# Two-layer transformer trunk with three attention kinds, cross attention and an MLP

A Trainium2 kernel in Tile, and a series of changes to it. Each change is traced through the code, then its result is given.

The kernel keeps eight hidden-state tiles in SBUF and runs two layers of mixer, cross attention and MLP over 512 tokens. The fp32 operands of projections and attention are split into a high and a low part, and `mm3` adds three TensorE products per tile into a PSUM bank. `weights` streams weight pieces through four `raw` and four `w` slots, with the high part copied on ScalarE and the low part subtracted on VectorE or GpSimd. `pipeline` runs attention units while `Filler` slips projection steps between them, and `tick` counts those steps to release delayed callbacks such as norms and table transposes. The framework derives semaphores and slot waits from the traced tile accesses, and `in_order` adds ordering edges among TensorE instructions.

## The inputs

The reference program's inputs, by name, type and shape:

~~~text
x: float32 [1, 512, 1024]
mem: float32 [1, 256, 1024]
positions: int32 [1, 512]
attn_norm: float32 [2, 1024]
w_in: float32 [2, 1024, 2336]
mla_q_norm: float32 [2, 256]
mla_w_uq: float32 [2, 256, 576]
mla_kv_norm: float32 [2, 128]
mla_w_ukv: float32 [2, 128, 768]
diff_lambda_q1: float32 [2, 32]
diff_lambda_k1: float32 [2, 32]
diff_lambda_q2: float32 [2, 32]
diff_lambda_k2: float32 [2, 32]
diff_sub_norm: float32 [2, 64]
w_out: float32 [2, 1024, 1024]
cross_norm: float32 [2, 1024]
mem_norm: float32 [2, 1024]
cross_wq: float32 [2, 1024, 1024]
cross_wkv: float32 [2, 1024, 2048]
cross_wo: float32 [2, 1024, 1024]
mlp_norm: float32 [2, 1024]
mlp_w1: float32 [2, 1024, 4096]
mlp_w2: float32 [2, 4096, 1024]
final_norm: float32 [1024]
~~~

## The kernel

This version passes the check below. Parts that the changes do not touch are left out, as marked.

~~~python
import math
import numpy as np
import concourse.bass as bass
import concourse.tile as tile
from concourse import mybir
from concourse.masks import make_identity
F32 = mybir.dt.float32
F32R = mybir.dt.float32r
I32 = mybir.dt.int32
AF = mybir.ActivationFunctionType
ALU = mybir.AluOpType
P = 128
D = 1024
KT = 8
S = 512
NQ = 4
MEM = 256
L = 2
MLA_H = 6
DIFF_H = 6
MOBA_H = 4
EPS = 1e-6
MASK = -1e30
FAR = -2.56e32
TOP = 3.0e38
N_ALIBI = DIFF_H + MOBA_H
SLOPES = [float(np.float32(2.0 ** (-8.0 * (h + 1) / N_ALIBI))) for h in range(N_ALIBI)]
KEY_COL = [0, 512, 896, 1152, 1280]
# ... lines 29 to 34 left out
MAGIC = 12582912.0
class Filler:
    def __init__(self):
        self.todo = []
        self.over = {None}
    def add(self, name, steps, after=None):
        self.todo.append((name, steps, after))
    def step(self):
        try:
            return next(self.todo[0][1])
        except StopIteration:
            self.todo.pop(0)
            return 0
    def run(self, time):
        busy = False
        while self.todo and self.todo[0][2] in self.over and time > 0:
            time -= self.step()
            busy = True
        return busy
    def drain(self, name=None):
        while any(n == name for n, _, _ in self.todo) if name else self.todo:
            assert self.todo[0][2] in self.over
            self.step()
class Norm:
    def __init__(self):
        self.waiting = []
    def then(self, call):
        if self.waiting is None:
            call()
        else:
            self.waiting.append(call)
class Trunk:
    def __init__(self, nc, tc, pools, a, out):
        self.nc, self.tc, self.a, self.out = nc, tc, a, out
        self.const, self.sb, self.ps = pools
        self.n = 0
        self.label = "x"
        self.wcount = 0
        self.last_pe = None
        self.hooks = []
        self.fast_sums = False
    def name(self, s):
        self.n += 1
        return f"{s}_{self.label}_{self.n}"
    def pair(self, tag):
        return self.sb.tile([P, 2, S], F32R, tag=tag, name=self.name(tag), bufs=self.bufs[tag])
    def tmp(self):
        return self.sb.tile([P, S], F32, tag="tmp", name=self.name("tmp"), bufs=self.bufs["tmp"])
    def small(self, w):
        tag = "small" if w <= 8 else "tmp"
        w0 = 8 if w <= 8 else S
        return self.sb.tile([P, w0], F32, tag=tag, name=self.name("small"), bufs=self.bufs[tag])[:, :w]
    def psum(self, tag):
        return self.ps.tile([P, S], F32, tag=tag, name=self.name(tag), bufs=self.pbufs[tag])
    def split(self, hi, lo, x, gain=None):
        nc = self.nc
        if gain is None:
            nc.scalar.copy(hi, x)
            nc.vector.tensor_tensor(lo, x, hi.bitcast(F32), ALU.subtract)
        else:
            nc.scalar.activation(hi, x, AF.Copy, scale=gain)
            nc.vector.scalar_tensor_tensor(lo, x, gain, hi.bitcast(F32), ALU.mult, ALU.subtract)
    def weights(self, src):
        nc = self.nc
        n = src.shape[1]
        with self.tc.high_priority(offset=self.whp):
            raw = self.sb.tile([P, S], F32, tag="raw", name=self.name("raw"), bufs=self.bufs["raw"])[:, :n]
            nc.sync.dma_start(raw, src)
            w = self.pair("w")[:, :, :n]
            nc.scalar.copy(w[:, 0, :], raw)
            self.wcount += 1
            eng = nc.gpsimd if self.pool_lo(self.wcount) else nc.vector
            eng.tensor_tensor(w[:, 1, :], raw, w[:, 0, :].bitcast(F32), ALU.subtract)
        return w
    def pool_lo(self, n):
        return n % 2 == 0
    def in_order(self, ins, hold=True):
        if self.last_pe is not None and (hold and self.level >= 1 or self.level == 2):
            self.tc.add_manual_dep(ins.ins, self.last_pe,
                                   mybir.DependencyInfo(mybir.DependencyClass.NoSync, mybir.DependencyReason.DATA),
                                   reason="program order")
        self.last_pe = ins.ins.name
    def mm(self, out, lhs, rhs, start, stop, hold=True):
        self.in_order(self.nc.tensor.matmul(out, lhs, rhs, start=start, stop=stop), hold)
    def transpose(self, out, x):
        self.in_order(self.nc.tensor.transpose(out, x, self.ident))
    def mm3(self, out, lhs, rhs, first, last):
        mm = self.mm
        mm(out, lhs[0], rhs[0], start=first, stop=False, hold=False)
        mm(out, lhs[0], rhs[1], start=False, stop=False, hold=False)
        mm(out, lhs[1], rhs[0], start=False, stop=last, hold=False)
    def proj_steps(self, src, x, n=S, order=range(KT)):
        o = self.psum("mm")
        ws = {}
        for j, k in enumerate(order):
            if k // 4 not in ws:
                g = k // 4
                ws[g] = self.weights(src[:, g * S:(g + 1) * S])
            w = ws[k // 4]
            ks = slice(k % 4 * P, (k % 4 + 1) * P)
            self.mm3(o[:, :n], (w[:, 0, ks], w[:, 1, ks]), x(k), j == 0, j == KT - 1)
            self.tick(n / S)
            yield 3 * n / 2.4
        return o
    def proj(self, src, x, n=S, order=range(KT)):
        return self.run_all(self.proj_steps(src, x, n, order))
    def after(self, ticks, call):
        self.hooks.append([ticks, call])
    def tick(self, n=1):
        for h in self.hooks:
            h[0] -= n
        while any(h[0] <= 0 for h in self.hooks):
            h = next(h for h in self.hooks if h[0] <= 0)
            self.hooks.remove(h)
            h[1]()
    def flush(self):
        while self.hooks:
            self.tick(min(h[0] for h in self.hooks))
    @staticmethod
    def run_all(steps):
        while True:
            try:
                next(steps)
            except StopIteration as e:
                return e.value
    def rsqrt(self, out, x, cols):
        nc = self.nc
        y = self.small(cols)
        nc.gpsimd.tensor_tensor(y, x, self.mhalf[:, :cols], ALU.pow)
        z = self.small(cols)
        nc.vector.tensor_tensor(z, y, y, ALU.mult)
        nc.vector.tensor_tensor(z, z, x, ALU.mult)
        nc.vector.tensor_scalar(z, z, -0.5, 1.5, ALU.mult, ALU.add)
        nc.vector.tensor_tensor(out, y, z, ALU.mult)
    def column_sums(self, sq, ones, ntok, w):
        o = self.psum("t")
        for j in range(ntok):
            self.mm(o[:, j * w:(j + 1) * w], sq[:, j * P:(j + 1) * P], ones, True, True)
        return o
    def row_bcast(self, col, ntok, heads=1, tag="t"):
        o = self.psum(tag)
        if heads > 1:
            w = self.tmp()
            g = ntok * heads
            self.nc.vector.tensor_copy(w.rearrange("p (g d) -> p g d", g=g),
                                       col[:, :g].unsqueeze(2).to_broadcast([P, g, P // heads]))
        for j in range(ntok):
            if heads == 1:
                src = col[:, j:j + 1].to_broadcast([P, P])
            else:
                src = w[:, j * P:(j + 1) * P]
            self.transpose(o[:, j * P:(j + 1) * P], src)
        return o
    def rms_cols(self, sq, ntok, width, bufs):
        ms = self.column_sums(sq, self.ones2, ntok, 2)
        v = self.small(NQ)
        self.nc.vector.tensor_scalar(v[:, :ntok], ms[:, :2 * ntok:2], 1.0 / width, EPS, ALU.mult, ALU.add)
        r = self.sb.tile([P, NQ], F32, tag=f"rcol{bufs}", name=self.name("rcol"), bufs=bufs)
        self.rsqrt(r[:, :ntok], v[:, :ntok], ntok)
        return r
    def norm(self, sq, ntok, bufs):
        n = Norm()
        def columns():
            n.col = self.rms_cols(sq, ntok, D, bufs)
            self.after(self.chain, rows)
        def rows():
            b = self.row_bcast(n.col, ntok)
            w = ntok * P
            n.rows = self.sb.tile([P, w], F32, tag=f"rows{bufs}", name=self.name("rows"), bufs=bufs)
            self.nc.scalar.copy(n.rows, b[:, :w])
            for call in n.waiting:
                call()
            n.waiting = None
        self.after(3, columns)
        return n
    def sum_squares_start(self):
        self.sq = None
    def sum_squares_add(self, x, last):
        nc = self.nc
        s = self.tmp()
        n = x.shape[1]
        nc.scalar.activation(s[:, :n], x, AF.Square)
        if self.sq is not None:
            eng = nc.vector if last or self.fast_sums else nc.gpsimd
            eng.tensor_tensor(s[:, :n], s[:, :n], self.sq[:, :n], ALU.add)
        self.sq = s
    def norm_input(self, k, gain, tag="A"):
        p = self.pair(tag)
        x = self.h[k]
        self.split(p[:, 0, :], p[:, 1, :], x, gain[:, k:k + 1])
        self.sum_squares_add(x, k == KT - 1)
        return p
    def setup(self):
        nc, a, const = self.nc, self.a, self.const
        self.h = []
        for k in range(KT):
            t = const.tile([P, S], F32, name=f"h{k}")
            nc.scalar.dma_start(t, a["xT"][k])
            self.h.append(t)
        self.ident = const.tile([P, P], F32, name="ident")
        make_identity(nc, self.ident)
        self.ones2 = const.tile([P, 2], F32, name="ones2")
        nc.vector.memset(self.ones2, 1.0)
        self.halves = const.tile([P, 2], F32, name="halves")
        nc.vector.memset(self.halves, 0.0)
        nc.vector.memset(self.halves[0:64, 0:1], 1.0)
        nc.vector.memset(self.halves[64:128, 1:2], 1.0)
        self.mhalf = const.tile([P, 8], F32, name="mhalf")
        nc.vector.memset(self.mhalf, -0.5)
        self.gains = {}
        for name, w in (("g_attn", L * KT), ("g_q", L * 2), ("g_kv", L), ("g_sub", L), ("g_cross", L * KT),
                        ("g_mem", L * KT), ("g_mlp", L * KT), ("g_final", KT)):
            t = const.tile([P, w], F32, name=name)
            nc.gpsimd.dma_start(t, a[name])
            self.gains[name] = t
        for l in range(L):
            li = 0.8 - 0.6 * math.exp(-0.3 * l)
            g = self.gains["g_sub"][:, l:l + 1]
            nc.vector.tensor_scalar_mul(g, g, 1.0 - li)
        self.qscale = const.tile([P, 5], F32, name="qscale")
        for t in range(5):
            for e in range(2):
                h = 2 * t + e
                d = 32 if t < 3 else 64
                nc.vector.memset(self.qscale[64 * e:64 * e + 64, t:t + 1], d ** -0.5 / SLOPES[h])
    def setup_lambda(self):
# ... lines 261 to 270 left out
        self.neg_lam = const.tile([P, L], F32, name="neg_lam")
# ... lines 272 to 276 left out
    def setup_rotary(self):
        nc, const = self.nc, self.const
        pc = self.pos_col = const.tile([P, NQ], I32, name="pos_col")
        nc.gpsimd.dma_start(pc, self.a["pos_col"])
        inv = const.tile([P, 16], F32, name="inv")
        for j in range(16):
            nc.gpsimd.memset(inv[:, j:j + 1], INV[j])
        pf = const.tile([P, NQ], F32, name="pos_f")
# ... lines 285 to 296 left out
        for c in (PI2_1, PI2_2, PI2_3):
            for part in (high, low):
                r2 = self.small(64)
                nc.vector.scalar_tensor_tensor(r2, part, -c, r, ALU.mult, ALU.add)
                r = r2
        again = self.small(64)
        nc.vector.tensor_scalar(again, r, 1.0 / (2 * math.pi), MAGIC, ALU.mult, ALU.add)
        nc.vector.tensor_scalar_sub(again, again, MAGIC)
        for c in (PI2_1, PI2_2, PI2_3):
            r2 = self.small(64)
            nc.vector.scalar_tensor_tensor(r2, again, -c, r, ALU.mult, ALU.add)
            r = r2
        rc = self.small(64)
        nc.vector.tensor_scalar(rc, r, math.pi, -math.pi, ALU.min, ALU.max)
        sin, cos, ab = self.small(64), self.small(64), self.small(64)
        nc.scalar.activation(sin, rc, AF.Sin)
        nc.vector.scalar_tensor_tensor(ab, rc, -1.0, rc, ALU.mult, ALU.min)
        nc.vector.tensor_scalar_add(ab, ab, math.pi / 2)
        nc.scalar.activation(cos, ab, AF.Sin)
        nsin = self.small(64)
        nc.vector.tensor_scalar_mul(nsin, sin, -1.0)
        def v(t):
            return t.rearrange("p (i f) -> p i f", f=16)
        def table(name, groups, scale):
            t = self.tmp().rearrange("p (i c) -> p i c", c=P)
            for j, src in enumerate(groups):
                dst = t[:, :, 16 * j:16 * j + 16]
                if src is None:
                    nc.vector.memset(dst, scale)
                else:
                    nc.vector.tensor_scalar_mul(dst, v(src), scale)
            def turn():
                o = self.psum("t")
                for i in range(NQ):
                    self.transpose(o[:, i * P:(i + 1) * P], t[:, i, :])
                nc.scalar.copy(res, o)
            res = const.tile([P, S], F32, name=name)
            self.after(12, turn)
            return res
        rope = [cos, cos, nsin, sin]
        one = [None] * 4
        sc = 96.0 ** -0.5
        self.tab_q = table("tab_q", one + rope, sc)
        self.tab_k = table("tab_k", [nsin, sin, nsin, sin, cos, cos, cos, cos], 1.0)
    def setup_distances(self):
        nc, a, const = self.nc, self.a, self.const
        pc = self.pos_col
        tri = const.tile([P, S], F32, name="causal")
        nc.gpsimd.memset(tri, 0.0)
        nc.gpsimd.affine_select(tri[:, S - P:], tri[:, S - P:], [[-1, P]], ALU.is_ge, MASK, base=0,
                                channel_multiplier=1)
        self.causal = tri
        pr = self.sb.tile([P, S], I32, tag="tmp", name="pos_row", bufs=self.bufs["tmp"])
        nc.gpsimd.dma_start(pr, a["pos_row"].to_broadcast([P, S]))
        parts = []
        for src, w, kind in ((pr, S, "row"), (pc, NQ, "col")):
            got = []
            for op, arg in ((ALU.arith_shift_right, 12), (ALU.bitwise_and, 4095)):
                if kind == "row":
                    i = self.sb.tile([P, S], I32, tag="tmp", name=self.name("pi"), bufs=self.bufs["tmp"])
                    f = self.tmp()
                else:
                    i = const.tile([P, NQ], I32, name=self.name("pi"))
                    f = const.tile([P, NQ], F32, name=self.name("pf"))
                nc.vector.tensor_single_scalar(i, src, arg, op)
                nc.vector.tensor_copy(f, i)
                got.append(f)
            parts.append(got)
        (rh, rl), (ch, cl) = parts
        self.dneg = []
        for i in range(NQ):
            n = (i + 1) * P
            d = const.tile([P, n], F32, name=f"dneg{i}")
# ... lines 370 to 377 left out
    def evict_values(self, ps):
        nc = self.nc
        v = self.pair("B").rearrange("p a s -> p (a s)").rearrange("p (t j d) -> p t j d", j=4, d=64)
        src = ps.rearrange("p (t e d) -> p t e d", e=2, d=64)
        hi, lo = v[:, :, 0::3, :], v[:, :, 1:3, :]
        nc.scalar.copy(hi, src)
        nc.vector.tensor_tensor(lo, src, hi.bitcast(F32), ALU.subtract)
        return v
    def scores(self, i, q, k, bias, slope):
        nc = self.nc
        n = (i + 1) * P
        s = self.psum("s")
        qs = slice(i * P, (i + 1) * P)
        self.mm3(s[:, :n], (q(0, qs), q(1, qs)), (k(0, slice(0, n)), k(1, slice(0, n))), True, True)
        t = self.tmp()
        st = self.small(2)
        nc.vector.tensor_tensor_reduce(out=t[:, :n], in0=s[:, :n], in1=bias, scale=-slope, scalar=TOP,
                                       op0=ALU.add, op1=ALU.min, accum_out=st[:, 0:1])
        nc.scalar.activation(t[:, :n], t[:, :n], AF.Exp, bias=st[:, 0:1], scale=-1.0, accum_out=st[:, 1:2])
        return t, st[:, 1:2]
# ... lines 398 to 413 left out
    def prob_tile(self):
        return self.sb.tile([P, 2, KEY_COL[NQ]], F32R, tag="pt", name=self.name("pt"), bufs=self.bufs["pt"])
    def mix(self, v, e, pt, o):
        nc = self.nc
        ps = self.psum("o")
        for j in range(NQ):
            lhs = v()[:, j, 2 * e:2 * e + 2, :].rearrange("p a d -> p (a d)")
            for part in range(2):
                self.mm(ps[:, j * P:], lhs, pt[:, part, KEY_COL[j]:KEY_COL[j + 1]], j == 0 and part == 0,
                        j == NQ - 1 and part == 1)
        mine, other = (slice(0, 64), slice(64, 128)) if e == 0 else (slice(64, 128), slice(0, 64))
        t = self.tmp()
        nc.scalar.copy(t[mine, :], ps[other, :])
        nc.vector.tensor_tensor(o[mine, :], ps[mine, :], t[mine, :], ALU.add)
    def finish_pair(self, o):
        p = self.pair("B")
        self.split(p[:, 0, :], p[:, 1, :], o)
        return p
    def head_units(self, maps, bias, slope, v, e, o, mixed, done=None):
        nc = self.nc
        st = {}
        def start(i):
            n = (i + 1) * P
            got = [self.scores(i, q, k, bias(i), slope) for q, k in maps]
            t, sm = got[0]
            if len(maps) == 1:
                r = self.small(1)
                nc.vector.reciprocal(r, sm)
                nc.vector.tensor_scalar_mul(t[:, :n], t[:, :n], r)
            else:
                t2, s2 = got[1]
                nc.vector.scalar_tensor_tensor(t[:, :n], t2[:, :n], mixed(i, sm, s2), t[:, :n], ALU.mult, ALU.add)
            st[i] = t
        def finish(i):
            if i == 0:
                st["pt"] = self.prob_tile()
            self.transpose_probs(i, st[i], st["pt"])
        def tail():
            self.mix(v, e, st["pt"], o())
            if done is not None:
                done()
        return [(lambda i=i: start(i), lambda i=i: finish(i), tail if i == NQ - 1 else None) for i in range(NQ)]
    def pipeline(self, units, fill, fill_time):
        started, tails = [], []
        for u in units + [None] * (self.skew + 1):
            late = tails
            tails = []
            if u is not None:
                u[0]()
                started.append(u)
            if not fill.run(fill_time):
                self.tick(2)
            if len(started) > self.skew or (u is None and started):
                _, finish, tail = started.pop(0)
                finish()
                if tail is not None:
                    tails.append(tail)
            for t in late:
                t()
        for t in tails:
            t()
    def mixer(self, l):
        nc, a = self.nc, self.a
        hn = self.hn
        outs = [None] * KT
        fill = Filler()
        def x(k):
            return hn[k][:, 0, :], hn[k][:, 1, :]
        def latent_steps(srcs, gain, width):
            cs = []
            sq = None
            for j, src in enumerate(srcs):
                ps = yield from self.proj_steps(src, x)
                c = self.tmp()
                nc.scalar.copy(c, ps)
                s = self.tmp()
                nc.scalar.activation(s, c, AF.Square)
                if sq is not None:
                    nc.vector.tensor_tensor(s, s, sq, ALU.add)
                sq = s
                cs.append(c)
            res = [None] * len(cs)
            def columns():
                ms = self.column_sums(sq, self.ones2, NQ, 2)
                v, f = self.small(NQ), self.small(NQ)
                nc.vector.tensor_tensor(v, self.hnorm.col, self.hnorm.col, ALU.mult)
                nc.vector.scalar_tensor_tensor(v, v, 1.0 / width, ms[:, :2 * NQ:2], ALU.mult, ALU.mult)
                nc.vector.tensor_scalar_add(v, v, EPS)
                self.rsqrt(f, v, NQ)
                nc.vector.tensor_tensor(f, f, self.hnorm.col, ALU.mult)
                self.after(self.chain, lambda: rows(f))
            def rows(f):
                b = self.row_bcast(f, NQ)
                for j, c in enumerate(cs):
                    nc.vector.scalar_tensor_tensor(c, c, gain[:, j:j + 1], b, ALU.mult, ALU.mult)
                    res[j] = self.pair("B")
                    self.split(res[j][:, 0, :], res[j][:, 1, :], c)
            self.after(2, lambda: self.hnorm.then(columns))
            return res
        def kv_steps():
            self.ckv = yield from latent_steps([a["w_in"][l, 0]], self.gains["g_kv"][:, l:l + 1], 128)
            ps = yield from self.proj_steps(a["w_in"][l, 1], x)
            t, u = self.tmp(), self.tmp()
            nc.vector.tensor_tensor(t[64:128], ps[64:128], self.tab_k[64:128], ALU.mult)
            nc.vector.tensor_tensor(u[64:128], ps[0:64], self.tab_k[0:64], ALU.mult)
            nc.vector.tensor_tensor(t[64:128], t[64:128], u[64:128], ALU.add)
            self.keys = []
            def keys():
                nc.vector.tensor_tensor(t[64:128], t[64:128], self.hnorm.rows[64:128], ALU.mult)
                for j in range(4):
                    kt = self.pair("B")
                    self.split(kt[64:128, 0, :], kt[64:128, 1, :], t[64:128])
                    self.keys.append(kt)
            self.hnorm.then(keys)
        def cq_steps():
            self.cq = yield from latent_steps([a["w_in"][l, 2], a["w_in"][l, 3]],
                                              self.gains["g_q"][:, 2 * l:2 * l + 2], 256)
        def mla_steps(p, got):
            while None in self.ckv + self.cq or not self.keys:
                self.tick()
            (ckv,), cq = self.ckv, self.cq
            ws = [self.weights(a["w_mla"][l, p, :, :4 * P]), self.weights(a["w_mla"][l, p, :, 4 * P:])]
            def wb(j):
                js = slice(j % 4 * P, (j % 4 + 1) * P)
                return ws[j // 4][:, 0, js], ws[j // 4][:, 1, js]
            ps = self.psum("mm")
            for i in range(NQ):
                isl = slice(i * P, (i + 1) * P)
                self.mm3(ps[:, isl], (ckv[:, 0, isl], ckv[:, 1, isl]), wb(5), True, True)
            got["v"] = self.evict_values(ps)
            self.tick(2)
            yield 1300
            ps = self.psum("mm")
            self.mm3(ps, wb(4), (ckv[:, 0, :], ckv[:, 1, :]), True, True)
            got["k"] = self.keys[2 * (p % 2):2 * (p % 2) + 2]
            for e, k in enumerate(got["k"]):
                self.split(k[0:64, 0, :], k[0:64, 1, :], ps[64 * e:64 * e + 64, :])
# ... lines 551 to 564 left out
        def mla_units(p, got):
            units = []
            oo = {}
            def o():
                if "o" not in oo:
                    oo["o"] = self.tmp()
                return oo["o"]
            def done():
                outs[p] = self.finish_pair(o())
            for e in range(2):
                def q(part, c, e=e):
                    return got["q"][e][:, part, c]
                def k(part, c, e=e):
                    return got["k"][e][:, part, c]
                units += self.head_units([(q, k)], lambda i: self.causal[:, S - (i + 1) * P:], 1.0,
                                         lambda: got["v"], e, o, None, done if e else None)
            return units
        def qk_steps(j, got, name, col=None):
            ps = yield from self.proj_steps(a["w_in"][l, j], x)
            def evict():
                t = self.tmp()
                if col is None:
                    nc.vector.tensor_tensor(t, ps, self.hnorm.rows, ALU.mult)
                else:
                    nc.vector.scalar_tensor_tensor(t, ps, self.qscale[:, col:col + 1], self.hnorm.rows, ALU.mult, ALU.mult)
                p = self.pair("B")
                self.split(p[:, 0, :], p[:, 1, :], t)
                got[name] = p
            self.hnorm.then(evict)
        def pair_steps(p, got):
            yield from qk_steps(5 + 3 * p, got, "q", p)
            yield from qk_steps(6 + 3 * p, got, "k")
            ps = yield from self.proj_steps(a["w_in"][l, 4 + 3 * p], x)
            def evict():
                t = self.tmp()
                nc.vector.tensor_tensor(t, ps, self.hnorm.rows, ALU.mult)
                self.after(2, lambda: turn(t))
            def turn(t):
                vt = self.psum("t")
                for i in range(NQ):
                    self.transpose(vt[:, i * P:(i + 1) * P], t[:, i * P:(i + 1) * P])
                got["v"] = self.evict_values(vt)
            self.hnorm.then(evict)
        def pair_units(p, got):
            units = []
            oo = {}
            diff = p < 3
            d = 32 if diff else 64
            def o():
                if "o" not in oo:
                    oo["o"] = self.tmp()
                return oo["o"]
            def part_of(name, g):
                return lambda part, c: got[name][d * g:d * g + d, part, c]
            def r1():
                if "r1" not in oo:
                    oo["r1"] = self.sb.tile([P, 2 * NQ], F32, tag="r1", name=self.name("r1"), bufs=2)
                return oo["r1"]
            def mixed(e):
                def factor(i, s1, s2):
                    r = self.small(2)
                    nc.vector.reciprocal(r[:, 0:1], s2)
                    nc.vector.scalar_tensor_tensor(r[:, 1:2], r[:, 0:1], self.neg_lam[:, l:l + 1], s1, ALU.mult, ALU.mult)
                    nc.vector.reciprocal(r1()[:, 2 * i + e:2 * i + e + 1], s1)
                    return r[:, 1:2]
                return factor
            def done_diff():
                ot, r = o(), r1()
                sq = self.tmp()
                nc.scalar.activation(sq, ot, AF.Square)
                def columns():
                    ms = self.column_sums(sq, self.halves, NQ, 2)
                    vv, f = self.small(8), self.small(8)
                    nc.vector.tensor_tensor(vv, r, r, ALU.mult)
                    nc.vector.scalar_tensor_tensor(vv, vv, 1.0 / 64, ms[:, :8], ALU.mult, ALU.mult)
                    nc.vector.tensor_scalar_add(vv, vv, EPS)
                    self.rsqrt(f, vv, 8)
                    nc.vector.tensor_tensor(f, f, r, ALU.mult)
                    self.after(self.chain, lambda: scale(f))
                def scale(f):
                    fb = self.row_bcast(f, NQ, 2)
                    nc.vector.scalar_tensor_tensor(ot, ot, self.gains["g_sub"][:, l:l + 1], fb, ALU.mult, ALU.mult)
                    outs[3 + p] = self.finish_pair(ot)
                self.after(3, columns)
            def done():
                outs[3 + p] = self.finish_pair(o())
            for e in range(2):
                h = 2 * p + e
                if diff:
                    maps = [(part_of("q", 2 * e + m), part_of("k", 2 * e + m)) for m in range(2)]
                else:
                    maps = [(part_of("q", e), part_of("k", e))]
                last = (done_diff if diff else done) if e else None
                units += self.head_units(maps, lambda i: self.dneg[i], SLOPES[h], lambda: got["v"], e, o,
                                         mixed(e) if diff else None, last)
            return units
        got = {n: {} for n in "d0 d1 d2 m0 m1 m2 o0 o1".split()}
        steps = {"kv": kv_steps, "cq": cq_steps}
        units = {}
        for p in range(3):
            steps[f"d{p}"] = lambda p=p: pair_steps(p, got[f"d{p}"])
            steps[f"m{p}"] = lambda p=p: mla_steps(p, got[f"m{p}"])
            units[f"d{p}"], units[f"m{p}"] = pair_units(p, got[f"d{p}"]), mla_units(p, got[f"m{p}"])
        for p in range(2):
            steps[f"o{p}"] = lambda p=p: pair_steps(3 + p, got[f"o{p}"])
# ... lines 670 to 674 left out
        for n in self.unit_order.split():
            first = True
            for start, finish, tail in units[n]:
# ... lines 678 to 680 left out
                seq.append((start, finish, tail))
            start, finish, tail = seq[-1]
            seq[-1] = (lambda n=n, start=start: (start(), fill.over.add(n))), finish, tail
        self.pipeline(seq, fill, self.fill_time)
        fill.drain()
        self.flush()
        return outs
    def add_to_h(self, m, ps):
        nc = self.nc
        nc.vector.tensor_tensor(self.h[m], ps, self.h[m], ALU.add)
    def output(self, w, outs, gain, order=range(KT)):
        self.sum_squares_start()
        hn = []
        for m in range(KT):
            ps = self.proj(w[m], lambda k: (outs[k][:, 0, :], outs[k][:, 1, :]), S, order)
            self.add_to_h(m, ps)
            hn.append(self.norm_input(m, gain))
        self.hn = hn
        self.hnorm = self.norm(self.sq, NQ, 2)
    def cross_memory_steps(self, l):
        nc, a = self.nc, self.a
        mem = []
        self.sum_squares_start()
        for j in range(4):
            raw = self.sb.tile([P, S], F32, tag="raw", name=self.name("mem"), bufs=self.bufs["raw"])
            nc.sync.dma_start(raw, a["memT"][j])
            p = self.pair("A").rearrange("p a (k m) -> p a k m", m=MEM)
            for i in range(2):
                k = 2 * j + i
                src = raw[:, i * MEM:(i + 1) * MEM]
                self.split(p[:, 0, i, :], p[:, 1, i, :], src, self.gains["g_mem"][:, l * KT + k:l * KT + k + 1])
                if l == 0:
                    self.sum_squares_add(src, True)
                mem.append((p[:, 0, i, :], p[:, 1, i, :]))
            yield 0
        if l == 0:
            self.mem_norm = self.norm(self.sq, 2, 1)
        norm = self.mem_norm
        keys, vals = [], [[None, None], [None, None]]
        for m in range(0, KT, 2):
            p = self.pair("B").rearrange("p a (k m) -> p a k m", m=MEM)
            for i in range(2):
                ps = yield from self.proj_steps(a["w_ck"][l, m + i], lambda k: mem[k], MEM)
                def evict(p=p, i=i, ps=ps):
                    t = self.tmp()
                    nc.vector.tensor_tensor(t[:, :MEM], ps[:, :MEM], norm.rows, ALU.mult)
                    self.split(p[:, 0, i, :], p[:, 1, i, :], t[:, :MEM])
                norm.then(evict)
                keys.append((p[:, 0, i, :], p[:, 1, i, :]))
        for c in range(4):
# ... lines 731 to 752 left out
        def q_steps(h):
            for m in (2 * h, 2 * h + 1):
                ps = yield from self.proj_steps(a["w_cq"][l, m], lambda k: (hn[k][:, 0, :], hn[k][:, 1, :]))
                def evict(m=m, ps=ps):
                    t = self.tmp()
                    nc.vector.scalar_tensor_tensor(t, ps, 1.0 / 16.0, self.hnorm.rows, ALU.mult, ALU.mult)
                    q = qs[m] = self.pair("B")
                    self.split(q[:, 0, :], q[:, 1, :], t)
                self.hnorm.then(evict)
# ... lines 762 to 771 left out
    def cross_units(self, h, qs, outs):
        nc = self.nc
        st = {}
        def start(g):
            q = qs[2 * h], qs[2 * h + 1]
            s = self.psum("s")
            for i in range(2):
                ts = slice((2 * g + i) * P, (2 * g + i + 1) * P)
                for d in range(2):
                    self.mm3(s[:, i * MEM:(i + 1) * MEM], (q[d][:, 0, ts], q[d][:, 1, ts]), self.ckeys[2 * h + d],
                             d == 0, d == 1)
            nm, sm, r = self.small(2), self.small(2), self.small(2)
            nc.vector.tensor_reduce(nm, s.rearrange("p (i m) -> p i m", m=MEM), mybir.AxisListType.X, ALU.max,
                                    negate=True)
            e = st[g] = self.tmp()
            for i in range(2):
                ms = slice(i * MEM, (i + 1) * MEM)
                nc.scalar.activation(e[:, ms], s[:, ms], AF.Exp, bias=nm[:, i:i + 1], scale=1.0,
                                     accum_out=sm[:, i:i + 1])
            nc.vector.reciprocal(r, sm)
            for i in range(2):
                ms = slice(i * MEM, (i + 1) * MEM)
                nc.vector.tensor_scalar_mul(e[:, ms], e[:, ms], r[:, i:i + 1])
        def finish(g):
            if g == 0:
                st["pt"] = self.prob_tile()
            e, pt = st[g], st["pt"]
            o = self.psum("t")
            for i in range(2):
                for t in range(2):
                    self.transpose(o[:, (2 * t + i) * P:(2 * t + i + 1) * P],
                                   e[:, i * MEM + t * P:i * MEM + (t + 1) * P])
            ov = o.rearrange("p (t q) -> p t q", t=2)
            hi, lo = (pt[:, part, :2 * S].rearrange("p (t q) -> p t q", t=2)[:, :, g * 256:(g + 1) * 256]
                      for part in range(2))
            nc.scalar.copy(hi, ov)
            nc.vector.tensor_tensor(lo, ov, hi.bitcast(F32), ALU.subtract)
        def tail():
            pt = st["pt"]
            for d in range(2):
                ps = self.psum("o")
                cs = slice((h % 2) * 256 + d * P, (h % 2) * 256 + (d + 1) * P)
                for t in range(2):
                    v = self.cvals[t][h // 2]
                    self.mm3(ps, (v[:, 0, cs], v[:, 1, cs]),
                             (pt[:, 0, t * S:(t + 1) * S], pt[:, 1, t * S:(t + 1) * S]), t == 0, t == 1)
                p = outs[2 * h + d] = self.pair("B")
                self.split(p[:, 0, :], p[:, 1, :], ps)
        return [(lambda: start(0), lambda: finish(0), None), (lambda: start(1), lambda: finish(1), tail)]
    def mlp(self, l, gain):
# ... lines 822 to 827 left out
                def evict(m=m, ps=ps):
                    t = self.tmp()
                    nc.vector.scalar_tensor_tensor(t, ps, 0.0, self.hnorm.rows, ALU.max, ALU.mult)
                    s = self.tmp()
                    nc.scalar.activation(s, t, AF.Square)
                    p = acts[m] = self.pair("B")
                    self.split(p[:, 0, :], p[:, 1, :], s)
                self.hnorm.then(evict)
            return acts
        def down(c, acts):
            last = c == 3
            if last:
                self.sum_squares_start()
                self.hn = []
            for m in range(KT):
                ps = self.proj(a["w2"][l, c, m], lambda k: (acts[k][:, 0, :], acts[k][:, 1, :]))
                self.add_to_h(m, ps)
                if last:
                    if gain is None:
                        self.sum_squares_add(self.h[m], m == KT - 1)
                    else:
                        self.hn.append(self.norm_input(m, gain))
        acts = up(0)
        for c in range(4):
            nxt = up(c + 1) if c < 3 else None
            down(c, acts)
            acts = nxt
        self.hnorm = self.norm(self.sq, NQ, 2)
    def run(self):
        nc = self.nc
        self.bufs = {"A": 8, "B": 19, "tmp": 10, "small": 40, "raw": 4, "w": 4,
                     "pt": 2}
        self.fill_order = "d0 cq kv m0 d1 m1 d2 m2 o0 o1"
        self.unit_order = "d0 m0 d1 m1 d2 m2 o0 o1"
        self.skew = 2
        self.fill_time = 1800
        self.cross_fill_time = 5000
        self.chain = 7
        self.level = 1
        self.whp = 0
        self.pbufs = {"mm": 3, "s": 2, "t": 2, "o": 1}
        self.setup()
        g = self.gains
        self.sum_squares_start()
        self.fast_sums = True
        self.hn = [self.norm_input(k, g["g_attn"][:, :KT]) for k in range(KT)]
        self.fast_sums = False
        self.hnorm = self.norm(self.sq, NQ, 2)
        self.after(7, self.setup_rotary)
        self.after(9, self.setup_distances)
        self.after(12, self.setup_lambda)
        for l in range(L):
            gs = slice(l * KT, (l + 1) * KT)
            outs = self.mixer(l)
            self.output(self.a["w_out"][l], outs, g["g_cross"][:, gs], (3, 0, 4, 1, 5, 2, 6, 7))
            outs = self.cross(l)
            self.output(self.a["w_co"][l], outs, g["g_mlp"][:, gs])
            self.mlp(l, g["g_attn"][:, (l + 1) * KT:(l + 2) * KT] if l + 1 < L else None)
        self.flush()
        for k in range(KT):
            t = self.tmp()
            nc.vector.scalar_tensor_tensor(t, self.h[k], g["g_final"][:, k:k + 1], self.hnorm.rows, ALU.mult, ALU.mult)
            nc.sync.dma_start(self.out[k], t)
INV = [float(v) for v in np.array(
    [1.0, 0.5623413324356079, 0.3162277638912201, 0.17782793939113617, 0.10000000149011612, 0.05623413249850273,
# ... lines 893 to 897 left out
    def tiles(w):
        k, m = w.shape
        return np.ascontiguousarray(
            w.reshape(k // P, P, m // P, P).transpose(2, 1, 0, 3).reshape(m // P, P, k))
    def cols(w, n):
        return np.ascontiguousarray(w.reshape(L, n, P).transpose(2, 0, 1).reshape(P, L * n))
# ... lines 904 to 942 left out
    def per_layer(w):
        return np.stack([tiles(w[l]) for l in range(L)])
# ... lines 945 to 952 left out
def build(nc, tc, a, out):
    with tc.tile_pool(name="const", bufs=1) as const, tc.tile_pool(name="sb", bufs=1) as sb, \
            tc.tile_pool(name="ps", bufs=1, space=bass.MemoryType.PSUM) as ps:
        Trunk(nc, tc, (const, sb, ps), a, out).run()
def kernel(**inputs):
# ... lines 958 to 961 left out
    a = {k: nc.dram_tensor(k, v.shape, mybir.dt.from_np(v.dtype), kind="ExternalInput").ap()
         for k, v in arrays.items()}
    out = nc.dram_tensor("outT", (KT, P, S), F32, kind="ExternalOutput").ap()
# ... lines 965 to 970 left out
~~~

## The check

Each version is built for the chip and then run in the instruction-level simulator with its race detector on. The run must end, and the outputs must be finite and agree with the reference within bounds. A version can fail by a data race (a PSUM bank conflict among them), a semaphore race, a deadlock, NaN or inf, wrong values, a read of memory that it has not written, or a refusal by the build. The simulator fills memory that was never written with NaN and refuses most reads of bytes that still belong to an earlier tile. Tile gives a tile its slot at its first write; tiles of one tag take their slots in the order in which the code first writes them, while other ready work may be reordered; a deadlock over slots is found when the kernel is built.

## Change 1, to the kernel above

This one passes the check and is taken as given; a later change starts from it.

~~~diff
--- before.py
+++ after.py
@@ -97,14 +97,13 @@
     def weights(self, src):
         nc = self.nc
         n = src.shape[1]
-        with self.tc.high_priority(offset=self.whp):
-            raw = self.sb.tile([P, S], F32, tag="raw", name=self.name("raw"), bufs=self.bufs["raw"])[:, :n]
-            nc.sync.dma_start(raw, src)
-            w = self.pair("w")[:, :, :n]
-            nc.scalar.copy(w[:, 0, :], raw)
-            self.wcount += 1
-            eng = nc.gpsimd if self.pool_lo(self.wcount) else nc.vector
-            eng.tensor_tensor(w[:, 1, :], raw, w[:, 0, :].bitcast(F32), ALU.subtract)
+        raw = self.sb.tile([P, S], F32, tag="raw", name=self.name("raw"), bufs=self.bufs["raw"])[:, :n]
+        nc.sync.dma_start(raw, src)
+        w = self.pair("w")[:, :, :n]
+        nc.scalar.copy(w[:, 0, :], raw)
+        self.wcount += 1
+        eng = nc.gpsimd if self.pool_lo(self.wcount) else nc.vector
+        eng.tensor_tensor(w[:, 1, :], raw, w[:, 0, :].bitcast(F32), ALU.subtract)
         return w
     def pool_lo(self, n):
         return n % 2 == 0
~~~

## Change 2, on top of change 1

~~~diff
--- before.py
+++ after.py
@@ -107,21 +107,21 @@
         return w
     def pool_lo(self, n):
         return n % 2 == 0
-    def in_order(self, ins, hold=True):
-        if self.last_pe is not None and (hold and self.level >= 1 or self.level == 2):
+    def in_order(self, ins):
+        if self.last_pe is not None:
             self.tc.add_manual_dep(ins.ins, self.last_pe,
                                    mybir.DependencyInfo(mybir.DependencyClass.NoSync, mybir.DependencyReason.DATA),
                                    reason="program order")
         self.last_pe = ins.ins.name
-    def mm(self, out, lhs, rhs, start, stop, hold=True):
-        self.in_order(self.nc.tensor.matmul(out, lhs, rhs, start=start, stop=stop), hold)
+    def mm(self, out, lhs, rhs, start, stop):
+        self.in_order(self.nc.tensor.matmul(out, lhs, rhs, start=start, stop=stop))
     def transpose(self, out, x):
         self.in_order(self.nc.tensor.transpose(out, x, self.ident))
     def mm3(self, out, lhs, rhs, first, last):
         mm = self.mm
-        mm(out, lhs[0], rhs[0], start=first, stop=False, hold=False)
-        mm(out, lhs[0], rhs[1], start=False, stop=False, hold=False)
-        mm(out, lhs[1], rhs[0], start=False, stop=last, hold=False)
+        mm(out, lhs[0], rhs[0], start=first, stop=False)
+        mm(out, lhs[0], rhs[1], start=False, stop=False)
+        mm(out, lhs[1], rhs[0], start=False, stop=last)
     def proj_steps(self, src, x, n=S, order=range(KT)):
         o = self.psum("mm")
         ws = {}
@@ -862,8 +862,6 @@
         self.fill_time = 1800
         self.cross_fill_time = 5000
         self.chain = 7
-        self.level = 1
-        self.whp = 0
         self.pbufs = {"mm": 3, "s": 2, "t": 2, "o": 1}
         self.setup()
         g = self.gains
~~~

The change makes `in_order` tie every TensorE instruction to the one traced before it, and drops the `hold` argument and the settings `level` and `whp`. Two things are to be checked: whether the full TensorE order can be met together with the slot waits on `w`, `B`, `tmp` and the PSUM tags, and whether no remaining code reads `self.level` or `self.whp` or passes `hold`.

`add_manual_dep` now ties each matmul and transpose to `self.last_pe`, traced before it, so a circle needs a slot wait on a reader traced after the waiting write. A projection in `proj_steps` finishes before the next opens, so it holds two of four `w` slots. `scores`, `mix` and `rms_cols` read off their PSUM tiles before they return. A norm's rows come 3 + `self.chain` = 10 ticks on; memory projections take four ticks each, so two finished `mm` tiles and a running one fit three slots. Under `self.skew` = 2 four score tiles, `o` and four tiles of `latent_steps` hold at most nine of ten `tmp`. During the last units of `d2`, four `outs`, six pairs for `d2` and `m2`, two of `keys`, and four pairs for `o0` and `o1` hold 16 of 19 `B`. These waits all point backwards.

Only the old test in `in_order` read `self.level`, and the version it starts from has no `high_priority` line to read `self.whp`. `hold=False` stood in `mm3`, whose three calls now omit it. `column_sums` and `mix` pass `mm` five positional arguments.

Verdict: it passes the check.

Result: the version passed the check.

## Change 3, to the kernel above

~~~diff
--- before.py
+++ after.py
@@ -72,6 +72,7 @@
         self.wcount = 0
         self.last_pe = None
         self.hooks = []
+        self.ahead = []
         self.fast_sums = False
     def name(self, s):
         self.n += 1
@@ -97,7 +98,9 @@
     def weights(self, src):
         nc = self.nc
         n = src.shape[1]
-        with self.tc.high_priority(offset=self.whp):
+        if self.ahead:
+            return self.ahead.pop(0)
+        if True:
             raw = self.sb.tile([P, S], F32, tag="raw", name=self.name("raw"), bufs=self.bufs["raw"])[:, :n]
             nc.sync.dma_start(raw, src)
             w = self.pair("w")[:, :, :n]
@@ -106,6 +109,8 @@
             eng = nc.gpsimd if self.pool_lo(self.wcount) else nc.vector
             eng.tensor_tensor(w[:, 1, :], raw, w[:, 0, :].bitcast(F32), ALU.subtract)
         return w
+    def fetch_first(self, src, n):
+        self.ahead = [self.weights(src[:, j * S:(j + 1) * S]) for j in range(n)]
     def pool_lo(self, n):
         return n % 2 == 0
     def in_order(self, ins, hold=True):
@@ -171,19 +176,11 @@
         for j in range(ntok):
             self.mm(o[:, j * w:(j + 1) * w], sq[:, j * P:(j + 1) * P], ones, True, True)
         return o
-    def row_bcast(self, col, ntok, heads=1, tag="t"):
-        o = self.psum(tag)
-        if heads > 1:
-            w = self.tmp()
-            g = ntok * heads
-            self.nc.vector.tensor_copy(w.rearrange("p (g d) -> p g d", g=g),
-                                       col[:, :g].unsqueeze(2).to_broadcast([P, g, P // heads]))
+    def row_bcast(self, col, ntok):
+        o = self.psum("t")
         for j in range(ntok):
-            if heads == 1:
-                src = col[:, j:j + 1].to_broadcast([P, P])
-            else:
-                src = w[:, j * P:(j + 1) * P]
-            self.transpose(o[:, j * P:(j + 1) * P], src)
+            js = slice(j * P, (j + 1) * P)
+            self.transpose(o[:, js], col[:, js] if col.shape[1] > NQ else col[:, j:j + 1].to_broadcast([P, P]))
         return o
     def rms_cols(self, sq, ntok, width, bufs):
         ms = self.column_sums(sq, self.ones2, ntok, 2)
@@ -455,9 +452,9 @@
         return [(lambda i=i: start(i), lambda i=i: finish(i), tail if i == NQ - 1 else None) for i in range(NQ)]
     def pipeline(self, units, fill, fill_time):
         started, tails = [], []
-        for u in units + [None] * (self.skew + 1):
-            late = tails
-            tails = []
+        for u in units + [None] * (self.skew + self.tail_skew):
+            late = [t for n, t in tails if n <= 0]
+            tails = [(n - 1, t) for n, t in tails if n > 0]
             if u is not None:
                 u[0]()
                 started.append(u)
@@ -467,10 +464,10 @@
                 _, finish, tail = started.pop(0)
                 finish()
                 if tail is not None:
-                    tails.append(tail)
+                    tails.append((self.tail_skew - 1, tail))
             for t in late:
                 t()
-        for t in tails:
+        for _, t in tails:
             t()
     def mixer(self, l):
         nc, a = self.nc, self.a
@@ -598,7 +595,7 @@
             def evict():
                 t = self.tmp()
                 nc.vector.tensor_tensor(t, ps, self.hnorm.rows, ALU.mult)
-                self.after(2, lambda: turn(t))
+                self.after(3, lambda: turn(t))
             def turn(t):
                 vt = self.psum("t")
                 for i in range(NQ):
@@ -640,9 +637,12 @@
                     nc.vector.tensor_scalar_add(vv, vv, EPS)
                     self.rsqrt(f, vv, 8)
                     nc.vector.tensor_tensor(f, f, r, ALU.mult)
-                    self.after(self.chain, lambda: scale(f))
-                def scale(f):
-                    fb = self.row_bcast(f, NQ, 2)
+                    w = self.tmp()
+                    nc.vector.tensor_copy(w.rearrange("p (g d) -> p g d", d=64),
+                                          f.unsqueeze(2).to_broadcast([P, 2 * NQ, 64]))
+                    self.after(self.chain, lambda: scale(w))
+                def scale(w):
+                    fb = self.row_bcast(w, NQ)
                     nc.vector.scalar_tensor_tensor(ot, ot, self.gains["g_sub"][:, l:l + 1], fb, ALU.mult, ALU.mult)
                     outs[3 + p] = self.finish_pair(ot)
                 self.after(3, columns)
@@ -702,7 +702,7 @@
         mem = []
         self.sum_squares_start()
         for j in range(4):
-            raw = self.sb.tile([P, S], F32, tag="raw", name=self.name("mem"), bufs=self.bufs["raw"])
+            raw = self.tmp()
             nc.sync.dma_start(raw, a["memT"][j])
             p = self.pair("A").rearrange("p a (k m) -> p a k m", m=MEM)
             for i in range(2):
@@ -857,15 +857,17 @@
         nc = self.nc
         self.bufs = {"A": 8, "B": 19, "tmp": 10, "small": 40, "raw": 4, "w": 4,
                      "pt": 2}
-        self.fill_order = "d0 cq kv m0 d1 m1 d2 m2 o0 o1"
+        self.fill_order = "kv cq d0 m0 d1 m1 d2 m2 o0 o1"
         self.unit_order = "d0 m0 d1 m1 d2 m2 o0 o1"
         self.skew = 2
         self.fill_time = 1800
         self.cross_fill_time = 5000
-        self.chain = 7
+        self.chain = 8
+        self.tail_skew = 2
         self.level = 1
         self.whp = 0
         self.pbufs = {"mm": 3, "s": 2, "t": 2, "o": 1}
+        self.fetch_first(self.a["w_in"][0, 0], 2)
         self.setup()
         g = self.gains
         self.sum_squares_start()
~~~

The change fetches two weight pieces before `setup`, puts `kv` first in `fill_order`, delays tails and hooks, moves the `memT` loads into `tmp` tiles, and moves the spread of `f` from `row_bcast` into `columns`. Two things are to be checked: whether the first two `weights` calls of the mixer ask for the pieces in `self.ahead`, and whether `turn` writes `tab_k` before `kv_steps` reads it.

`fetch_first` runs while `self.ahead` is empty, so its two `weights` calls load columns 0 to 511 and 512 to 1023 of `w_in[0, 0]`. With `kv` first, `latent_steps` projects `a["w_in"][l, 0]` and asks for the same slices at `j` = 0 and `j` = 4, and `self.ahead.pop(0)` returns them in that order. The pieces match.

`self.after(7, self.setup_rotary)` counts from the mixer's first step, since nothing printed in `run` ticks before it. At tick 7 `table` creates `tab_k`, but its only write, `nc.scalar.copy(res, o)` in `turn`, is put off by `self.after(12, turn)` to tick 19. `proj_steps` ticks eight times per projection. `kv_steps` ends `w_in[l, 0]` at tick 8 and `w_in[l, 1]` at tick 16, then traces the multiply that reads `self.tab_k[64:128]`. No write of `tab_k` is traced by then, so the multiply has no writer to wait for, and the later copy is ordered behind this read. VectorE reads a table that nothing has filled, which would also give wrong keys on a chip.

Verdict: it reads memory that it has not written, or goes out of bounds.

Result: the version read memory that it had not written, or went out of bounds.

~~~text
RuntimeError: Attempt to read data for sbuf tensor tab_k_301 (id: 76) accessed memory that's uninitialized
~~~

## Change 4, to the kernel above

~~~diff
--- before.py
+++ after.py
@@ -108,21 +108,21 @@
         return w
     def pool_lo(self, n):
         return n % 2 == 0
-    def in_order(self, ins, hold=True):
-        if self.last_pe is not None and (hold and self.level >= 1 or self.level == 2):
+    def in_order(self, ins):
+        if self.last_pe is not None:
             self.tc.add_manual_dep(ins.ins, self.last_pe,
                                    mybir.DependencyInfo(mybir.DependencyClass.NoSync, mybir.DependencyReason.DATA),
                                    reason="program order")
         self.last_pe = ins.ins.name
-    def mm(self, out, lhs, rhs, start, stop, hold=True):
-        self.in_order(self.nc.tensor.matmul(out, lhs, rhs, start=start, stop=stop), hold)
+    def mm(self, out, lhs, rhs, start, stop):
+        self.in_order(self.nc.tensor.matmul(out, lhs, rhs, start=start, stop=stop))
     def transpose(self, out, x):
         self.in_order(self.nc.tensor.transpose(out, x, self.ident))
     def mm3(self, out, lhs, rhs, first, last):
         mm = self.mm
-        mm(out, lhs[0], rhs[0], start=first, stop=False, hold=False)
-        mm(out, lhs[0], rhs[1], start=False, stop=False, hold=False)
-        mm(out, lhs[1], rhs[0], start=False, stop=last, hold=False)
+        mm(out, lhs[0], rhs[0], start=first, stop=False)
+        mm(out, lhs[0], rhs[1], start=False, stop=False)
+        mm(out, lhs[1], rhs[0], start=False, stop=last)
     def proj_steps(self, src, x, n=S, order=range(KT)):
         o = self.psum("mm")
         ws = {}
~~~

The change removes the `hold` argument and the test of `self.level`, so that `in_order` ties each matmul and transpose to the one traced before it. Two things are to be checked: whether this order can be met together with the slot waits on the PSUM tags and on the tiles that `weights` fills under `high_priority`, and whether every caller of `mm` and `in_order` fits the shorter signatures.

`self.pbufs` holds eight PSUM tiles. `scores`, `mix`, `rms_cols` and `turn` read off their `s`, `o` and `t` tiles before they return. An `mm` tile can wait for `self.hnorm.then(evict)` or, in `cross_memory_steps`, for `norm.then(evict)`: the rows come 3 + 7 = 10 ticks after the norm is requested, a projection of `S` tokens takes eight ticks and one of `MEM` tokens four, so at tick 10 two finished tiles and a running one fit the three slots. Of four `w` slots a projection in `proj_steps` uses two, and its 24 matmuls are traced before the next projection opens; `raw` is read in the call that loads it. A high-priority copy into a reused `w` slot still waits for matmuls traced earlier. Four score tiles, `o` and four tiles of `latent_steps` hold at most nine of ten `tmp`, and during the last units of `d2` four `outs`, six pairs for `d2` and `m2`, two of `keys`, and four pairs for `o0` and `o1` hold 16 of 19 `B`. The new edges also run only to `self.last_pe`, traced earlier, so no circle closes.

`mm` now takes `out, lhs, rhs, start, stop`. `column_sums` and `mix` pass five positional arguments, and `mm3` names `start` and `stop` only. `mm` and `transpose` give `in_order` one instruction, which is its only parameter.

Verdict: it passes the check.

Result: the version passed the check.
